# A change to a kernel

A Trainium2 kernel in raw Bass. Each change is traced through the code before it is run; then its result is given, and at the end why.

## The inputs

From the reference program:

~~~python
D_MODEL = 1024
BATCH = 1
SEQ = 256
DEPTH = 2
HEAD_DIM = 64
N_HEADS_SB = 8
N_HEADS_MOBA = 8
W_SB = N_HEADS_SB * HEAD_DIM
W_MOBA = N_HEADS_MOBA * HEAD_DIM
N_BRANCH = 2
IN_COLS = 3 * W_SB + 3 * W_MOBA + N_BRANCH * D_MODEL
SB_Q_BLOCK = 128
MOBA_BLOCK = 256
MOBA_TOPK = 3
MOBA_Q_CHUNK = 16
REL_BUCKETS = 32
REL_MAX_DIST = 128
D_FF = 3584
N_EXPERTS = 8
TOP_K = 2
D_FF_EXPERT = 3584
N_DENSE = (DEPTH + 1) // 2
N_MOE = DEPTH // 2
N_MOD = 6
EPS = 1e-6
NEG_INF = -1e30
kernel_name = 'hybrid_stickbreak_moba_moe_block'
_drawn_inputs = setup_inputs
def setup_inputs(seed: int = 0) -> dict:
    key = jax.random.key(seed)
    ks = jax.random.split(key, 20)
    f32 = jnp.float32
    def w(k, shape, fan_in, mult=1.0):
        return jax.random.normal(k, shape, f32) * (mult * fan_in ** -0.5)
    def gain(k, shape):
        return 1.0 + 0.05 * jax.random.normal(k, shape, f32)
    return {
        'x': jax.random.normal(ks[0], (BATCH, SEQ, D_MODEL), f32),
        'c': jax.random.normal(ks[1], (BATCH, D_MODEL), f32),
        'w_mod': w(ks[2], (DEPTH, D_MODEL, N_MOD * D_MODEL), D_MODEL, 0.5),
        'b_mod': 0.01 * jax.random.normal(ks[3], (DEPTH, N_MOD * D_MODEL), f32),
        'g_mix_pre': gain(ks[4], (DEPTH, D_MODEL)),
        'g_mix_post': gain(ks[5], (DEPTH, D_MODEL)),
        'g_ffn_pre': gain(ks[6], (DEPTH, D_MODEL)),
        'g_ffn_post': gain(ks[7], (DEPTH, D_MODEL)),
        'w_in': w(ks[8], (DEPTH, D_MODEL, IN_COLS), D_MODEL),
        'w_proj_sb': w(ks[9], (DEPTH, W_SB, D_MODEL), W_SB),
        'w_proj_moba': w(ks[10], (DEPTH, W_MOBA, D_MODEL), W_MOBA),
        'w_out': w(ks[11], (DEPTH, D_MODEL, D_MODEL), D_MODEL),
        'rel_bias': 0.5 * jax.random.normal(ks[12], (REL_BUCKETS, N_HEADS_MOBA), f32),
        'w1_dense': w(ks[13], (N_DENSE, D_MODEL, D_FF), D_MODEL),
        'w3_dense': w(ks[14], (N_DENSE, D_MODEL, D_FF), D_MODEL),
        'w2_dense': w(ks[15], (N_DENSE, D_FF, D_MODEL), D_FF),
        'w_router': w(ks[16], (N_MOE, D_MODEL, N_EXPERTS), D_MODEL),
        'w1_moe': w(ks[17], (N_MOE, N_EXPERTS, D_MODEL, D_FF_EXPERT), D_MODEL),
        'w3_moe': w(ks[18], (N_MOE, N_EXPERTS, D_MODEL, D_FF_EXPERT), D_MODEL),
        'w2_moe': w(ks[19], (N_MOE, N_EXPERTS, D_FF_EXPERT, D_MODEL), D_FF_EXPERT),
    }
def setup_inputs(seed=0):
    import zlib
    import numpy as np
    out = dict(_drawn_inputs(seed))
    spreads = {}
    factors = {}
    for name, (base, spread) in spreads.items():
        noise = np.random.default_rng([zlib.crc32(name.encode()), seed]).standard_normal(out[name].shape)
        drawn = base * np.exp(spread * noise) if base else spread * noise
        out[name] = __import__('jax').numpy.asarray(drawn.astype(out[name].dtype))
    for name, factor in factors.items():
        out[name] = (out[name] * factor).astype(out[name].dtype)
    return out
~~~

## The kernel

This version passes the check below. Parts that the changes do not touch are left out, as marked.

~~~python
from contextlib import ExitStack
import concourse.bass as bass
from concourse import mybir
F32 = mybir.dt.float32
F32R = mybir.dt.float32r
I32 = mybir.dt.int32
ALU = mybir.AluOpType
ACT = mybir.ActivationFunctionType
AX = mybir.AxisListType.X
P = 128
D = 1024
KC = D // P
S = 256
C = S // P
DH = 64
HEADS = 8
DEPTH = 2
NB = 512
UNIT = 2048
FF = 3584
FBLK = FF // NB
E = 8
# ... lines 23 to 26 left out
MIX_UNITS = 28
# ... lines 28 to 30 left out
LEAD = 2
MODS = 48
# ... lines 33 to 35 left out
NEG = -1e30
# ... lines 37 to 40 left out
MOE0 = MIX1 + MIX_UNITS
# ... lines 42 to 66 left out
def build(nc, x_d, c_d, mod_units, b_mod, g_rows, pre_units,
          rel_bias, w_router, moe_units, onehot_d, dist_scratch, xn_rows, y_rows, out_d):
    with ExitStack() as ctx:
        def sb(name, shape, dt=F32):
            return ctx.enter_context(nc.sbuf_tensor(name, shape, dt))
        def sem(name):
            return ctx.enter_context(nc.semaphore(name))
# ... lines 74 to 82 left out
        wide = sb("wide", [P, 2 * C * D])
        gates = wide[:].rearrange("p (c n) -> p c n", c=C)
        xn = wide[:, 0:C * D].rearrange("p (c n) -> p c n", c=C)
# ... lines 86 to 88 left out
        gat = vals[:, 1, 0, 0:S].rearrange("p (c s) -> p c s", c=C)
        h32e = vals[:, 0, :, :].rearrange("p c n -> p (c n)").rearrange("p (k t) -> p k t", k=KC)
        qk = sb("qk", [P, 4 * 4 * S])
        qkT = qk[:].rearrange("p (b c t) -> p b c t", b=4, c=4)
        merged = qk[:, 0:C * D].rearrange("p (c n) -> p c n", c=C)
# ... lines 94 to 106 left out
        bias = sb("bias", [P, HEADS, S])
        gate = sb("gate", [P, D])
        eb = sb("eb", [P, 2, 384])
# ... lines 110 to 117 stand in the diff
        nonesR = sb("nonesR", [P, P], F32R)
        modT = sb("modT", [P, DEPTH * MODS])
        nones = sb("nones", [P, P])
# ... lines 121 to 126 left out
        ids = sb("ids", [P, E])
        rank = sb("rank", [P, E])
        ss = sb("ss", [P, 8])
        rstd = sb("rstd", [P, 8])
        nhalf = sb("nhalf", [P, 8])
        A = sb("A", [P, KC])
# ... lines 133 to 135 left out
        rt = at[:, 1, 0:192].rearrange("p (n c e) -> p n c e", n=12, c=C)
# ... lines 137 to 143 left out
        jrow = sb("jrow", [P, ITEMS])
        wpair = sb("wpair", [P, 2, C])
        rpair = sb("rpair", [P, 2, C])
# ... lines 147 to 152 stand in the diff
        relx = qk[0:BUCKETS + 1, 2690:2690 + HEADS]
        distb = qk[0:HEADS, 2700:2700 + 384]
        ps = ctx.enter_context(nc.psum_tensor("ps", [P, 8, NB], F32))
        bank = [ps[:, i, :] for i in range(8)]
        def hidden_half(b):
            return slice(4 * (b % 2), 4 * (b % 2) + 4)
# ... lines 159 to 183 left out
        const = sem("const")
        onepass = sem("onepass")
# ... lines 186 to 192 left out
        dve_link = sem("dve_link")
        pool_link = sem("pool_link")
        sq_done = sem("sq_done")
        rstd_done = sem("rstd_done")
        xn_done = sem("xn_done")
# ... lines 198 to 224 left out
        gd_done = sem("gd_done")
        gps_done = sem("gps_done")
        gate_sb = sem("gate_sb")
# ... lines 228 to 233 stand in the diff
        gh_done = sem("gh_done")
        gl_done = sem("gl_done")
        yp_done = sem("yp_done")
# ... lines 237 to 244 left out
        mem_done = sem("mem_done")
        pos_done = sem("pos_done")
# ... lines 247 to 249 left out
        gath_done = sem("gath_done")
        tokid_set = sem("tokid_set")
        rows_out = sem("rows_out")
# ... lines 253 to 255 left out
        h32e_done = sem("h32e_done")
        ehi_done = sem("ehi_done")
        elo_done = sem("elo_done")
        yg_done = sem("yg_done")
# ... lines 260 to 293 left out
        def split_hi(act, s, r=0, halves=(0, 1)):
            if 0 in halves:
                act.wait_ge(raw_full[slot(s)], dma_value(s, r))
                wait_at_least(act, unit_used, freed(s, r))
            for h in halves:
                part = slice(h * D, (h + 1) * D)
                nc.scalar.activation(whi[:, home(s), part], raw[:, slot(s), part], ACT.Copy).then_inc(hi_done, 1)
        def split_lo(dve, s, r=0, halves=(0, 1)):
            if 0 in halves:
                wait_at_least(dve, unit_used, freed(s, r))
            for h in halves:
                part = slice(h * D, (h + 1) * D)
                dve.wait_ge(hi_done, splits(s, r) * 2 + (h + 1))
                nc.vector.tensor_tensor(wlo[:, home(s), part], raw[:, slot(s), part],
                                        whi[:, home(s), part].bitcast(F32), ALU.subtract).then_inc(lo_done, 1)
# ... lines 309 to 321 left out
        SH = [0, 24, 48, 72]
# ... lines 323 to 329 left out
        NEXT = [None, FFN0, MIX1, MOE0]
# ... lines 331 to 415 left out
        def _(act):
            def first_norm():
# ... lines 418 to 430 left out
                for k in range(KC):
# ... lines 432 to 434 left out
                    nc.scalar.activation(hhi[:, k, :], h32[:, k, :], ACT.Identity, scale=A[:, k:k + 1],
                                         bias=modT[:, k:k + 1]).then_inc(hhi_done, 1)
                    if k > 1:
                        act.wait_ge(hlo_done, k - 1)
                    nc.scalar.activation(eb[:, k % 2, 0:S], h32[:, k, :], ACT.Identity, scale=A[:, k:k + 1],
                                         bias=modT[:, k:k + 1]).then_inc(eb_done, 1)
            def square_y(q, i):
                c, half = divmod(i, 2)
                cols = slice(half * NB, (half + 1) * NB)
                if q == 1:
                    act.wait_ge(yadd_done, 4 * (FBLK - 1) + i + 1)
                else:
                    y_product(act, q, i)
                if i == 0:
                    act.wait_ge(rstd_done, C * (q + 1))
                    act.wait_ge(at_done, 16 * (q // 2 + 1))
                if 4 * q + i:
                    act.wait_ge(ysq_done, 4 * q + i)
                scr = eb[:].rearrange("p a n -> p (a n)")[:, 0:NB]
                nc.scalar.activation(scr, yacc[:, c, cols] if q == 1 else bank[Y_BANK[q][i]], ACT.Square,
                                     scale=1.0 / 32, accum_out=ss[:, i:i + 1]).then_inc(ysq_done, 1)
            def square_x(n, c):
                act.wait_ge(x_done, C * (n - 1) + c + 1)
                act.wait_ge(sq_done, C * (n - 1) + c + 1)
                scr = at2[:].rearrange("p a b n -> p (a b n)")[:, 0:D]
                nc.scalar.activation(scr, x[:, c, :], ACT.Square, scale=1.0 / 32, accum_out=ss[:, 4 + c:5 + c])\
                    .then_inc(sq_done, 1)
            def hidden_a(n, c):
                act.wait_ge(xT_done, 4 * n + 2 * c + 1)
                if n == 3:
                    nc.scalar.activation(h32[:, 0:4, c * P:(c + 1) * P],
                                         bank[T_BANK[n][c]].rearrange("p (k t) -> p k t", k=4), ACT.Copy).then_inc(h32a, 4)
                    return
                if c == 0:
                    act.wait_ge(ab_done, AB[n] + 1)
                for k in range(4):
                    nc.scalar.activation(h32[:, k, c * P:(c + 1) * P], bank[T_BANK[n][c]][:, k * P:(k + 1) * P],
                                         ACT.Identity, scale=A[:, k:k + 1],
                                         bias=modT[:, SH[n] + k:SH[n] + k + 1]).then_inc(h32a, 1)
            def hidden_hi(n, c, half):
                cs = slice(c * P, (c + 1) * P)
# ... lines 476 to 498 stand in the diff
                split_hi(act, s0 + 1, halves=(1,))
# ... lines 500 to 508 stand in the diff
                    j = ORDER[l][i]
                    if l == 0 and i < 3:
# ... lines 511 to 520 left out
                    if j in (0, 1, 3, 4):
                        b = [0, 1, None, 2, 3][j]
                        nc.scalar.activation(qk[:, b * D:(b + 1) * D].rearrange("p (i n) -> p i n", i=2), src, ACT.Copy,
                                             scale=DH ** -0.5 if b % 2 == 0 else 1.0).then_inc(blk_evac, 1)
                    elif j in (2, 5):
                        nc.scalar.activation(vals[:, j // 4, :, :], src, ACT.Copy).then_inc(blk_evac, 1)
# ... lines 527 to 529 left out
                def after_scores(p):
                    z = ps[:, 4 + 2 * (p % 2):6 + 2 * (p % 2), 0:384]
                    if p < 4:
# ... lines 533 to 536 left out
                        nc.scalar.activation(eb[:], eb[:], ACT.Exp, scale=-1.0).then_inc(sb_exp1, 1)
                        act.wait_ge(sb_exp1, pair + 1)
                        nc.scalar.activation(eb[:], eb[:], ACT.Ln, bias=1.0).then_inc(sb_ln, 1)
                        return
                    for s in range(2):
# ... lines 542 to 545 left out
                        nc.scalar.activation(eb[:, s, S:384], eb[:, s, S:384], ACT.Exp,
                                             bias=nmx[:, 2 * s + 1:2 * s + 2],
# ... lines 548 to 614 left out
            def ffn_ghi(n, t, c, out):
                act.wait_ge(gT_done, t * n + (base_of[n] + c + 1))
                nc.scalar.activation(out, bank[6 + c][:].rearrange("p (k t) -> p k t", k=4),
                                     ACT.Copy).then_inc(gh_done, 1)
# ... lines 619 to 626 left out
            nc.scalar.activation(h32[:].rearrange("p k t -> p (k t)")[:, 0:D], x[:, 0, :], ACT.Square,
                                 scale=1.0 / 32, accum_out=ss[:, 0:1]).then_inc(sq_done, 1)
# ... lines 629 to 646 left out
            for t in range(1, FBLK):
                for j in range(6):
                    if j == 5:
                        ffn_ghi(2, t, 0, dense_hidden(t, 0))
                    split_hi(act, FFN0 + 4 + 6 * (t - 1) + j + LEAD)
                    if j == 1:
                        ffn_silu(2, t, FFN0 + 4 + 6 * (t - 1) + 2)
                    if j == 5:
# ... lines 655 to 667 stand in the diff
                    src = bank[2 + half][:, (k % 4) * P:(k % 4 + 1) * P]
                    nc.scalar.activation(h32e[:, k, :], src, ACT.Identity, scale=A[:, k:k + 1],
                                         bias=modT[:, SH[3] + k:SH[3] + k + 1]).then_inc(h32e_done, 1)
            def expert_hi(item, half):
                ks = slice(4 * half, 4 * half + 4)
# ... lines 673 to 680 stand in the diff
            def sums(p, half):
                nc.scalar.activation(yrow[:, half * NB:(half + 1) * NB], bank[4 + half], ACT.Copy).then_inc(yrow_done, 1)
            def item(n, p=None):
                if p is None:
                    for j in range(4):
                        if j:
                            split_hi(act, MOE0 + j + LEAD)
# ... lines 688 to 730 left out
        def _(dve):
            links = [0]
            def link(ins):
                links[0] += 1
                ins.then_inc(dve_link, 1)
                dve.wait_ge(dve_link, links[0])
            def normed(n, c):
                dve.wait_ge(rstd_done, C * n + c + 1)
                nc.vector.tensor_scalar(xn[:, c, :], x[:, c, :], rstd[:, c:c + 1], None, ALU.mult).then_inc(xn_done, 1)
# ... lines 740 to 761 left out
            def coefficients(n):
                dve.wait_ge(mod_done, 2 * SH_SC_UNITS[n])
                link(nc.vector.tensor_tensor(modT[:, SH[n]:SH[n] + 16], modT[:, SH[n]:SH[n] + 16],
                                             colsM[:, SH[n]:SH[n] + 16], ALU.add))
                nc.vector.scalar_tensor_tensor(A[:], modT[:, SC[n]:SC[n] + KC], 1.0,
                                               colsB[:, G_PRE[n]:G_PRE[n] + KC], ALU.add, ALU.mult)\
                    .then_inc(ab_done, 1)
            def hidden_b(n, c):
                dve.wait_ge(xT_done, 4 * n + 2 * c + 2)
                if n == 3:
                    nc.vector.tensor_copy(h32[:, 4:KC, c * P:(c + 1) * P],
                                          bank[T_BANK[n][c] + 1].rearrange("p (k t) -> p k t", k=4)).then_inc(h32b, 4)
                    return
                dve.wait_ge(ab_done, AB[n] + 1)
                for k in range(4, KC):
                    nc.vector.tensor_scalar(h32[:, k, c * P:(c + 1) * P],
                                            bank[T_BANK[n][c] + 1][:, (k - 4) * P:(k - 3) * P], A[:, k:k + 1],
                                            modT[:, SH[n] + k:SH[n] + k + 1], ALU.mult, ALU.add).then_inc(h32b, 1)
            def hidden_lo(n, c, half):
                cs = slice(c * P, (c + 1) * P)
                ks = slice(4 * half, 4 * half + 4)
                dve.wait_ge(hhi_done, HI[n] + 2 * c + half + 1)
                if half:
                    dve.wait_ge(h32b, KC * (n - 1) + 4 * (c + 1))
                nc.vector.tensor_tensor(hlo[:, ks, cs], h32[:, ks, cs], hhi[:, ks, cs].bitcast(F32),
                                        ALU.subtract).then_inc(hlo_done, 1)
            def gated_y(q, i):
                c, half = divmod(i, 2)
                cols = slice(half * NB, (half + 1) * NB)
                dve.wait_ge(gate_sb, 2 * (q + 1))
                if q == 1:
                    dve.wait_ge(yadd_done, 4 * (FBLK - 1) + i + 1)
                else:
                    dve.wait_ge(ysq_done, 4 * q + i + 1)
                nc.vector.tensor_tensor(merged[:, c, cols], yacc[:, c, cols] if q == 1 else bank[Y_BANK[q][i]],
                                        gate[:, cols], ALU.mult).then_inc(yg_done, 1)
            def residual(q, c):
                dve.wait_ge(yg_done, 4 * q + 2 * c + 2)
# ... lines 800 to 805 stand in the diff
                y_product(dve, 1, i)
                dve.wait_ge(yadd_done, 4 * (FBLK - 1) + i)
                nc.vector.tensor_tensor(yacc[:, c, cols], yacc[:, c, cols], bank[Y_BANK[1][i]], ALU.add)\
# ... lines 809 to 817 stand in the diff
                gated_y(q, 0)
# ... lines 819 to 858 stand in the diff
                dve.wait_ge(ab_done, AB[3] + 1)
                def wide(v):
                    return v.rearrange("p (k e) -> p k e", e=1).broadcast_to([P, KC, E])
                link(nc.vector.tensor_tensor(wrA[:], wr[:], wide(modT[:, SH[3]:SH[3] + KC]), ALU.mult))
                link(nc.vector.tensor_reduce(wsum[:], wrA[:].rearrange("p k e -> p e k"), AX, ALU.add))
                nc.vector.tensor_tensor(wrA[:], wr[:], wide(A[:]), ALU.mult).then_inc(wsum_done, 1)
            def gate_diag(q):
                dve.wait_ge(mod_done, 2 * GT_UNITS[q])
                link(nc.vector.tensor_tensor(gcol[:], modT[:, GT[q]:GT[q] + KC], colsM[:, GT[q]:GT[q] + KC], ALU.add))
                link(nc.vector.tensor_tensor(gcol[:], gcol[:], colsB[:, G_POST[q]:G_POST[q] + KC], ALU.mult))
                for k in range(KC):
                    nc.vector.tensor_scalar(gdiag[:, k * P:(k + 1) * P], ident[:], gcol[:, k:k + 1], None, ALU.mult)\
                        .then_inc(gd_done, 1)
# ... lines 872 to 875 left out
            def mixer(l):
                base = MIX1 if l else MIX0
                q = 2 * l
                def after_scores(p):
                    at_p = at2[:, p % 2, :, :]
                    for s in range(2):
                        z = bank[4 + 2 * (p % 2) + s]
                        if p < 4:
                            dve.wait_ge(sb_ln, 4 * l + p + 1)
                            nc.vector.scalar_tensor_tensor(at_p[:, s, :], z[:, 0:384], 0.0, eb[:, s, :], ALU.max,
                                                           ALU.add).then_inc(sb_sum, 1)
                        else:
# ... lines 888 to 891 left out
                            nc.vector.tensor_tensor(eb[:, s, 0:S], z[:, 0:S], bias[:, h, ::-1], ALU.add)\
                                .then_inc(dve_link, 1)
# ... lines 894 to 999 left out
            def dense_add(t, c, units):
                for half in range(2):
# ... lines 1002 to 1007 left out
                    nc.vector.tensor_tensor(yacc[:, c, cols], yacc[:, c, cols], bank[(0 if c else 4) + half][:],
                                            ALU.add).then_inc(yadd_done, 1)
            base_of = {2: FFN_BASE[0], 1: FFN_BASE[1]}
            nc.vector.memset(ones[:], 1.0).then_inc(const, 1)
            nc.vector.memset(nones[:], -1.0).then_inc(const, 1)
            nc.vector.memset(posI[:], -1.0).then_inc(const, 1)
            nc.vector.memset(wI[:], 0.0).then_inc(const, 1)
            dve.wait_ge(const, 9)
            link(nc.vector.tensor_scalar(rank[:], ids[:], 1.0 / 16, None, ALU.mult))
            dve.wait_ge(x_in[1], 16)
            nc.vector.scalar_tensor_tensor(h32[:].rearrange("p k t -> p (k t)")[:, D:2 * D], x[:, 1, :], 1.0 / D, x[:, 1, :],
                                           ALU.mult, ALU.mult, accum_out=ss[:, 1:2]).then_inc(sq1_done, 1)
# ... lines 1020 to 1027 stand in the diff
            first_norm()
            mixer(0)
            transition(0)
            for c in range(C):
# ... lines 1032 to 1036 left out
                nc.vector.tensor_tensor(hid[:, c, :], silu[:, c, :], bank[2 + c][:], ALU.mult).then_inc(g_done, 1)
# ... lines 1038 to 1040 left out
            for t in range(FBLK - 1):
                s0 = FFN0 + 4 + 6 * t
                for j in range(6):
# ... lines 1044 to 1050 left out
                    if t == 2 and j == 5:
                        gate_diag(1)
                    if t == 3 and j in (1, 2):
                        gate_take(1, j - 1)
                if t < FBLK - 2:
# ... lines 1056 to 1080 stand in the diff
                links[0] += 1
# ... lines 1082 to 1091 stand in the diff
            nc.vector.scalar_tensor_tensor(posI[:, :, 0:E], bank[5][:, 0:C * E].rearrange("p (c e) -> p c e", c=C), 1.0,
                                           mem, ALU.add, ALU.mult).then_inc(cur_done, 1)
            def slots_of(src):
                for c in range(C):
                    nc.vector.tensor_scalar(gat[:, c, :], iota[:], src[:, c:c + 1], None, ALU.is_equal)\
# ... lines 1097 to 1101 left out
                slots_of(cur[:, 0, :])
            def expert_lo(item, half):
                ks = slice(4 * half, 4 * half + 4)
# ... lines 1105 to 1115 stand in the diff
            link(nc.vector.tensor_tensor(w2, ex, w1, ALU.mult))
            link(nc.vector.tensor_tensor(comb, oh1, wide8(w1), ALU.mult))
# ... lines 1118 to 1126 stand in the diff
            def token_rows():
                work = at2[:, 1, 0, 0:5 * C * ITEMS].rearrange("p (n c i) -> p n c i", n=5, c=C)
                valid, row, low, high, junk = (work[:, i, :, :] for i in range(5))
                far = float(2 ** 16)
                place = posI[:, :, 0:ITEMS]
                link(nc.vector.tensor_scalar(valid, place, 1.0, None, ALU.is_ge))
                link(nc.vector.scalar_tensor_tensor(valid, place, float(P), valid, ALU.is_le, ALU.mult))
# ... lines 1134 to 1205 left out
            def last_gated(c):
                for half in range(2):
                    cols = slice(half * NB, (half + 1) * NB)
                    dve.wait_ge(comb_add, 2 * c + half + 1)
                    nc.vector.tensor_tensor(merged[:, c, cols], first_rows[:, c, cols], gate[:, cols], ALU.mult)\
                        .then_inc(yg_done, 1)
# ... lines 1212 to 1219 left out
            dve.wait_ge(yg_done, 16)
            dve.wait_ge(ry_done, 8)
            for half in range(2):
                cols = slice(half * NB, (half + 1) * NB)
                nc.vector.scalar_tensor_tensor(x[:, 1, cols], merged[:, 1, cols], rstd[:, 5:6], x[:, 1, cols], ALU.mult,
                                               ALU.add).then_inc(x_done, 1)
        @block.gpsimd
        def _(pool):
            links = [0]
            def link(ins):
                links[0] += 1
                ins.then_inc(pool_link, 1)
                pool.wait_ge(pool_link, links[0])
            nc.gpsimd.memset(relx, NEG).then_inc(relx_set, 1)
            nc.gpsimd.iota(tokid[:], pattern=[[P, C]], base=0, channel_multiplier=1,
                           allow_small_or_imprecise_dtypes=True).then_inc(tokid_set, 1)
            nc.gpsimd.iota(iota[:], pattern=[[1, P]], base=1, channel_multiplier=0,
                           allow_small_or_imprecise_dtypes=True).then_inc(const, 1)
            nc.gpsimd.iota(ids[:], pattern=[[1, E]], base=0, channel_multiplier=0,
# ... lines 1239 to 1246 stand in the diff
            pool.wait_ge(pool_link, links[0])
            def select(tile, op, step, channel, base, fill):
# ... lines 1249 to 1256 stand in the diff
                else:
                    link(nc.gpsimd.tensor_scalar(src, src, EPS, None, ALU.add))
                nc.gpsimd.tensor_tensor(rstd[:, at_col:at_col + 1], src, nhalf[:, 0:1], ALU.pow).then_inc(done, 1)
            def first_norm():
                for c in range(C):
                    pool.wait_ge(sq1_done if c else sq_done, 1)
                    inv_rms(rstd_done, ss[:, c:c + 1], c)
            def transition(q):
                n = q + 1
                for c in range(C):
                    pool.wait_ge(ysq_done, 4 * q + 2 * c + 2)
                    if c == 0 and q:
                        pool.wait_ge(x_done, C * q)
                    inv_rms(ry_done, ss[:, 2 * c:2 * c + 1], 4 + c, ss[:, 2 * c + 1:2 * c + 2])
                    pool.wait_ge(sq_done, C * n + c)
                    if c == 0:
                        pool.wait_ge(xn_done, C * n)
                    inv_rms(rstd_done, ss[:, 4 + c:5 + c], c)
            def last_norm():
                pool.wait_ge(x_done, C * 3)
# ... lines 1277 to 1279 left out
            def keep_earlier(p, s, fill_done):
                select(at2[:, p % 2, s, 0:P], ALU.is_gt, 1, -1, 0, 0.0)
                select(at2[:, p % 2, s, S:384], ALU.is_gt, 1, -1, 0, 0.0).then_inc(fill_done, 1)
# ... lines 1283 to 1292 left out
            def extra_items():
                pos, comb = posI[:, :, 0:E], rt[:, 6, :, :]
# ... lines 1295 to 1350 left out
            pool.wait_ge(xn_done, C * 4)
            pool.wait_ge(yrow_free, over * 16 + E * 16)
            pool.wait_ge(spare_set, over + E)
            nc.gpsimd.tensor_tensor(spare[:], tokid[:, 0:1], tokid[:, 1:2], ALU.add).then_inc(spare_set, 1)
# ... lines 1355 to 1367 left out
            nc.gpsimd.tensor_tensor(first_rows, first_rows, second_rows, ALU.add).then_inc(ysum_done, 1)
            last_norm()
        @block.tensor
        def _(pe):
# ... lines 1372 to 1379 left out
                return hi, lo
            def use(s, r=0):
                pe.wait_ge(lo_done, splits(s, r) * 2 + 1)
# ... lines 1383 to 1395 stand in the diff
                                                  rows_of[:, c, kk * P:(kk + 1) * P], ident[:])
                    ins.then_inc(xT_done, 1)
            def rows_half(s, a_hi, a_lo, kcs, out, first, last, c, between=None):
                w_hi, w_lo = unit(s, NB)
                cs = slice(c * P, (c + 1) * P)
# ... lines 1401 to 1417 left out
            def phase_start(n, banks, added=0):
                s0 = NEXT[n]
                for c in range(C):
                    for j in range(4):
# ... lines 1422 to 1432 left out
                            ins = rows_half(s0 + j, hhi, hlo, 4 * (j % 2), bank[banks[j] + c], j == 2, j % 2 == 1, c,
                                            between if (c, j) == (0, 3) else None)
                        if c:
# ... lines 1436 to 1444 stand in the diff
                base = MIX1 if l else MIX0
                def rows_step(s, a_hi, a_lo, kcs, banks, first, last, between=None):
                    w_hi, w_lo = unit(s, NB)
                    for c in range(C):
                        cs = slice(c * P, (c + 1) * P)
# ... lines 1450 to 1457 left out
                def columns_step(s, kh, b2, between):
                    w_hi, w_lo = unit(s, NB)
                    for cc in range(4):
                        out = bank[b2 + cc // 2][:, (cc % 2) * S:(cc % 2 + 1) * S]
                        cols = slice(cc * P, (cc + 1) * P)
                        for k in range(4):
                            if cc == 0 and k == 2:
                                rest(s)
                            kk = 4 * kh + k
# ... lines 1467 to 1491 left out
                def scores(p):
                    if p == 0:
                        pe.wait_ge(onepass, 2)
                    for s in range(2):
# ... lines 1496 to 1501 left out
                        if p < 4:
                            nc.tensor.matmul(z[:, 0:S], kT[:, 0:P], qT, start=True, stop=True)
                            nc.tensor.matmul(z[:, S:384], kT[:, P:S], qT[:, P:S], start=False, stop=True,
                                             skip_group_check=True).then_inc(z_done, 1)
# ... lines 1506 to 1509 left out
                def arguments(p):
                    for s in range(2):
                        z = bank[4 + 2 * (p % 2) + s]
                        if p < 4:
                            pe.wait_ge(lm_split, 8 * l + 2 * p + s + 1)
                            for part in (lm_hi[:, s, :], lm_lo[:, s, :]):
                                nc.tensor.matmul(z[:, 0:384], lowerR[:], part, start=False, stop=True,
                                                 skip_group_check=True)
# ... lines 1518 to 1717 left out
            def expert_down(s, r, part, b, first=False, last=False):
# ... lines 1719 to 1721 left out
                for k in range(2):
                    if k:
                        rest(s, r)
                    kk = 2 * part + k
# ... lines 1726 to 1772 left out
            pe.wait_ge(gate_sb, 6)
            def keep_busy(count):
                for i in range(count):
# ... lines 1776 to 1804 stand in the diff
                for k in range(4):
                    kk = 4 * half + k
                    ins = nc.tensor.transpose(bank[2 + half][:, k * P:(k + 1) * P], rows[:, kk * P:(kk + 1) * P], ident[:])
                ins.then_inc(gath_done, 1)
            def slot_tokens(n):
                pe.wait_ge(gat_done, n * 2 + 4)
                for c in range(C):
# ... lines 1812 to 1820 stand in the diff
                    t = n * FBLK + b
                    apart = p is None and b == 0
                    s0 = MOE0 if apart else BLOCK0 + 6 * b
# ... lines 1824 to 1912 left out
        halves = _tiles(w_in[:, UNIT:], 512, NB).transpose(1, 0, 2, 3).reshape(-1, P, UNIT)
# ... lines 1914 to 1955 left out
    rows = nc.dram_tensor("xn_rows", (S, D), F32, kind="Internal").ap()
# ... lines 1957 to 1960 left out
~~~

## The check

Each version is built for the chip and then run in the instruction-level simulator with its race detector on. The run must end, and the outputs must be finite and agree with the reference within bounds. A version can fail by a data race, a semaphore race, a deadlock, NaN or inf, wrong values, a read of memory that it has not written, or a refusal by the build. The simulator fills memory that was never written with NaN and refuses most reads of bytes that still belong to an earlier tile.

## Change 1, to the kernel above

~~~diff
--- before.py
+++ after.py
@@ -110,8 +110,8 @@
         at2 = sb("at2", [P, 2, 2, 384])
         at = at2[:, 0, :, :]
         ident = sb("ident", [P, P])
-        upper = sb("upper", [P, P])
-        lower = sb("lower", [P, P])
+        upper = at2[:, 0, 0, 0:P]
+        lower = at2[:, 0, 0, P:2 * P]
         ones = sb("ones", [P, P])
         iota = sb("iota", [P, P])
         lowerR = sb("lowerR", [P, P], F32R)
@@ -147,6 +147,11 @@
         ipair = sb("ipair", [P, 2 * C], mybir.dt.uint32)
         idx = sb("idx", [P, 1], mybir.dt.uint32)
         spare = sb("spare", [P, 1])
+        top8 = sb("top8", [P, C, E])
+        idx8 = sb("idx8", [P, C, E], mybir.dt.uint32)
+        memR = sb("memR", [P, C, E], F32R)
+        upperR = sb("upperR", [P, P], F32R)
+        onesR = sb("onesR", [P, P], F32R)
         rowsM = qk[0:DEPTH * MODS, 2048:2048 + P]
         rowsB = qk[0:64, 2176:2176 + P]
         onehot = qk[0:BUCKETS + 1, 2304:2304 + DIST]
@@ -228,6 +233,7 @@
         ysq_done = sem("ysq_done")
         ry_done = sem("ry_done")
         x_done = sem("x_done")
+        xh_done = sem("xh_done")
         silu_done = sem("silu_done")
         g_done = sem("g_done")
         gT_done = sem("gT_done")
@@ -476,23 +482,37 @@
                 act.wait_ge(h32b if half else h32a, KC * (n - 1) + 4 * (c + 1))
                 ks = slice(4 * half, 4 * half + 4)
                 nc.scalar.activation(hhi[:, ks, cs], h32[:, ks, cs], ACT.Copy).then_inc(hhi_done, 1)
+            def router_transition():
+                square_y(2, 0)
+                square_y(2, 1)
+                split_hi(act, MOE0, halves=(0,))
+                square_x(3, 0)
+                split_hi(act, MOE0, halves=(1,))
+                square_y(2, 2)
+                hidden_a(3, 0)
+                square_y(2, 3)
+                hidden_a(3, 1)
+                square_x(3, 1)
+                act.wait_ge(rstd_done, C * 4)
+                nc.scalar.activation(xn[:, 1, :], x[:, 1, :], ACT.Copy, scale=rstd[:, 1:2]).then_inc(xn_done, 1)
+                for c in range(C):
+                    act.wait_ge(xn_done, C * 3 + c + 1)
+                    act.dma_start(xn_rows[c * P:(c + 1) * P, :], xn[:, c, :]).then_inc(rows_out, 16)
+                split_hi(act, MOE0 + 1)
             def transition(q):
                 n = q + 1
-                s0 = NEXT[n] + (n < 3)
+                s0 = NEXT[n] + 1
                 square_y(q, 0)
                 square_y(q, 1)
                 split_hi(act, s0, halves=(0,))
                 square_x(n, 0)
-                if n == 3:
-                    hidden_a(n, 0)
                 split_hi(act, s0, halves=(1,))
                 split_hi(act, s0 + 1, halves=(0,))
                 if q != 1:
                     square_y(q, 2)
-                if n < 3:
-                    hidden_a(n, 0)
-                    hidden_hi(n, 0, 0)
-                    hidden_hi(n, 0, 1)
+                hidden_a(n, 0)
+                hidden_hi(n, 0, 0)
+                hidden_hi(n, 0, 1)
                 if q == 1:
                     square_y(q, 2)
                 square_y(q, 3)
@@ -500,9 +520,8 @@
                 split_hi(act, s0 + 2)
                 square_x(n, 1)
                 hidden_a(n, 1)
-                if n < 3:
-                    hidden_hi(n, 1, 0)
-                    hidden_hi(n, 1, 1)
+                hidden_hi(n, 1, 0)
+                hidden_hi(n, 1, 1)
             def mixer(l):
                 base = MIX1 if l else MIX0
                 def block_out(i):
@@ -655,13 +674,15 @@
                         ffn_ghi(2, t, 1, dense_hidden(t, 1))
             transition(1)
             mixer(1)
-            transition(2)
-            for c in range(C):
-                act.wait_ge(xn_done, C * 3 + c + 1)
-                act.dma_start(xn_rows[c * P:(c + 1) * P, :], xn[:, c, :]).then_inc(rows_out, 16)
+            router_transition()
             act.wait_ge(rexp_in, 1)
             nc.scalar.activation(rt[:, 9, :, 0], rt[:, 8, :, 0], ACT.Exp).then_inc(rexp, 1)
             nc.scalar.preload_act_table_set("silu_and_others")
+            def first_tokens(half):
+                act.wait_ge(gath_done, half + 1)
+                for k in range(4 * half, 4 * half + 2):
+                    nc.scalar.activation(h32e[:, k, :], bank[2 + 2 * half][:, (k % 2) * P:(k % 2 + 1) * P], ACT.Identity,
+                                         scale=A[:, k:k + 1], bias=modT[:, SH[3] + k:SH[3] + k + 1]).then_inc(h32e_done, 1)
             def tokens(item, half):
                 act.wait_ge(gath_done, item * 2 + (half + 1))
                 for k in range(4 * half, 4 * half + 4):
@@ -673,8 +694,9 @@
                 act.wait_ge(h32e_done, item * KC + (4 * half + 4))
                 nc.scalar.activation(hhi[:, ks, 0:P], h32e[:, ks, :], ACT.Copy).then_inc(ehi_done, 1)
             for half in range(2):
-                tokens(0, half)
+                first_tokens(half)
                 expert_hi(0, half)
+            split_hi(act, MOE0 + LEAD)
             act.wait_ge(zero_set, 1)
             act.dma_start(y_rows[(E - 1) * P:ITEMS * P, :].rearrange("(i p) d -> p i d", p=P),
                           first_rows[:, 0:1, :].broadcast_to([P, EXTRA + 1, D])).then_inc(zero_out, 16)
@@ -800,6 +822,26 @@
                 dve.wait_ge(ry_done, C * q + c + 1)
                 nc.vector.scalar_tensor_tensor(x[:, c, :], merged[:, c, :], rstd[:, 4 + c:5 + c], x[:, c, :],
                                                ALU.mult, ALU.add).then_inc(x_done, 1)
+            def residual_half(half):
+                cols = slice(half * NB, (half + 1) * NB)
+                dve.wait_ge(yg_done, 4 * 2 + 4)
+                dve.wait_ge(ry_done, C * 2 + 2)
+                nc.vector.scalar_tensor_tensor(x[:, 1, cols], merged[:, 1, cols], rstd[:, 5:6], x[:, 1, cols], ALU.mult,
+                                               ALU.add).then_inc(x_done if half else xh_done, 1)
+            def router_transition():
+                gated_y(2, 0)
+                gated_y(2, 1)
+                residual(2, 0)
+                gate_diag(3)
+                split_lo(dve, MOE0, halves=(0,))
+                gated_y(2, 2)
+                hidden_b(3, 0)
+                normed(3, 0)
+                gated_y(2, 3)
+                for half in range(2):
+                    residual_half(half)
+                hidden_b(3, 1)
+                split_lo(dve, MOE0, halves=(1,))
             def last_add(i):
                 c, half = divmod(i, 2)
                 cols = slice(half * NB, (half + 1) * NB)
@@ -809,9 +851,8 @@
                     .then_inc(yadd_done, 1)
             def transition(q):
                 n = q + 1
-                s0 = NEXT[n] + (n < 3)
-                if n < 3:
-                    coefficients(n)
+                s0 = NEXT[n] + 1
+                coefficients(n)
                 if q == 1:
                     last_add(0)
                     last_add(1)
@@ -819,40 +860,27 @@
                 gated_y(q, 1)
                 residual(q, 0)
                 split_lo(dve, s0, halves=(0,))
-                if n == 3:
-                    hidden_b(n, 0)
                 normed(n, 0)
                 split_lo(dve, s0, halves=(1,))
-                if n < 3:
-                    hidden_b(n, 0)
+                hidden_b(n, 0)
                 if q != 1:
                     gated_y(q, 2)
-                if n < 3:
-                    hidden_lo(n, 0, 0)
-                    hidden_lo(n, 0, 1)
+                hidden_lo(n, 0, 0)
+                hidden_lo(n, 0, 1)
                 if q == 1:
                     last_add(2)
                     last_add(3)
-                if n < 3:
-                    split_lo(dve, s0 + 1, halves=(0,))
+                split_lo(dve, s0 + 1, halves=(0,))
                 if q == 1:
                     gated_y(q, 2)
                 gated_y(q, 3)
-                if n < 3:
-                    split_lo(dve, s0 + 1, halves=(1,))
+                split_lo(dve, s0 + 1, halves=(1,))
                 residual(q, 1)
-                if n < 3:
-                    split_lo(dve, s0 + 2)
-                    normed(n, 1)
-                    hidden_b(n, 1)
-                else:
-                    split_lo(dve, s0 + 1, halves=(0,))
-                    hidden_b(n, 1)
-                    split_lo(dve, s0 + 1, halves=(1,))
-                    normed(n, 1)
-                if n < 3:
-                    hidden_lo(n, 1, 0)
-                    hidden_lo(n, 1, 1)
+                split_lo(dve, s0 + 2)
+                normed(n, 1)
+                hidden_b(n, 1)
+                hidden_lo(n, 1, 0)
+                hidden_lo(n, 1, 1)
             def router_weights():
                 coefficients(3)
                 dve.wait_ge(wr_in, 16)
@@ -1020,8 +1048,8 @@
             dve.wait_ge(x_in[0], 16)
             for c in range(C):
                 normed(0, c)
-            for whole, part in ((lower, lowerR), (nones, nonesR)):
-                nc.vector.tensor_copy(part[:], whole[:]).then_inc(onepass, 1)
+            for whole, part in ((lower, lowerR), (nones[:], nonesR), (upper, upperR), (ones[:], onesR)):
+                nc.vector.tensor_copy(part[:], whole).then_inc(onepass, 1)
             dve.wait_ge(cols_ps, 2)
             nc.vector.tensor_copy(colsM[:], bank[4][:, 0:DEPTH * MODS]).then_inc(cols_sb, 1)
             nc.vector.tensor_copy(colsB[:], bank[4][:, P:P + 64]).then_inc(cols_sb, 1)
@@ -1056,25 +1084,18 @@
                     dense_add(t, 0, s0 + 6)
             transition(1)
             mixer(1)
-            transition(2)
-            cand, oh1, oh2, t5, comb, mem = (rt[:, i, :, :] for i in (1, 2, 3, 4, 6, 7))
-            m1, m2, i1, w1, w2 = (rt[:, 10, :, i:i + 1] for i in range(5))
+            router_transition()
+            oh1, oh2, t5, comb = (rt[:, i, :, :] for i in (2, 3, 4, 6))
+            mem = memR[:].bitcast(F32)
+            m1, m2 = (top8[:, :, i:i + 1] for i in range(2))
+            w1, w2 = (rt[:, 10, :, i:i + 1] for i in range(2))
             dlt = rt[:, 8, :, 0:1]
             ex = rt[:, 9, :, 0:1]
             cnt = rt[:, 11, 0, :]
             lg = rt[:, 5, :, :]
             def wide8(v):
                 return v.broadcast_to([P, C, E])
-            rank8 = rank[:].rearrange("p (a e) -> p a e", a=1).broadcast_to([P, C, E])
-            def first_of_largest(values, top, onehot_out):
-                link(nc.vector.tensor_reduce(top, values, AX, ALU.max))
-                for c in range(C):
-                    links[0] += 1
-                    nc.vector.scalar_tensor_tensor(cand[:, c, :], values[:, c, :], top[:, c, :], rank[:], ALU.is_lt,
-                                                   ALU.add).then_inc(dve_link, 1)
-                dve.wait_ge(dve_link, links[0])
-                link(nc.vector.tensor_reduce(i1, cand, AX, ALU.min))
-                link(nc.vector.tensor_tensor(onehot_out, rank8, wide8(i1), ALU.is_equal))
+            ids8 = ids[:].rearrange("p (a e) -> p a e", a=1).broadcast_to([P, C, E])
             dve.wait_ge(lg_done, 1)
             dve.wait_ge(rstd_done, C * 4)
             for c in range(C):
@@ -1082,10 +1103,19 @@
                 nc.vector.scalar_tensor_tensor(lg[:, c, :], bank[4][:, c * E:(c + 1) * E], rstd[:, c:c + 1], off[:], ALU.mult,
                                                ALU.add).then_inc(dve_link, 1)
             dve.wait_ge(dve_link, links[0])
-            first_of_largest(lg, m1, oh1)
-            link(nc.vector.scalar_tensor_tensor(t5, oh1, NEG, lg, ALU.mult, ALU.add))
-            first_of_largest(t5, m2, oh2)
-            nc.vector.tensor_tensor(mem, oh1, oh2, ALU.add).then_inc(mem_done, 1)
+            for c in range(C):
+                links[0] += 1
+                nc.vector.max(top8[:, c, :], lg[:, c, :]).then_inc(dve_link, 1)
+            for c in range(C):
+                dve.wait_ge(dve_link, links[0] - 1 + c)
+                nc.vector.max_index(idx8[:, c, :], top8[:, c, :], lg[:, c, :]).then_inc(dve_link, 1)
+            links[0] += C
+            dve.wait_ge(dve_link, links[0])
+            for i, chosen in enumerate((oh1, oh2)):
+                links[0] += 1
+                nc.vector.tensor_tensor(chosen, ids8, wide8(idx8[:, :, i:i + 1]), ALU.is_equal).then_inc(dve_link, 1)
+            dve.wait_ge(dve_link, links[0])
+            nc.vector.tensor_tensor(memR[:], oh1, oh2, ALU.add).then_inc(mem_done, 1)
             nc.vector.tensor_tensor(dlt, m2, m1, ALU.subtract).then_inc(rexp_in, 1)
             dve.wait_ge(mem_done, 1)
             dve.wait_ge(pos_done, 1)
@@ -1105,11 +1135,23 @@
                 dve.wait_ge(ehi_done, item * 2 + (half + 1))
                 nc.vector.tensor_tensor(hlo[:, ks, 0:P], h32e[:, ks, :], hhi[:, ks, 0:P].bitcast(F32), ALU.subtract)\
                     .then_inc(elo_done, 1)
+            def first_tokens(half):
+                dve.wait_ge(gath_done, half + 1)
+                for k in range(4 * half + 2, 4 * half + 4):
+                    nc.vector.tensor_scalar(h32e[:, k, :], bank[3 + 2 * half][:, (k % 2) * P:(k % 2 + 1) * P],
+                                            A[:, k:k + 1],
+                                            modT[:, SH[3] + k:SH[3] + k + 1], ALU.mult, ALU.add).then_inc(h32e_done, 1)
             dve.wait_ge(cur_done, 1)
             slots_of(posI[:, :, 0])
+            split_lo(dve, MOE0 + 1, halves=(0,))
+            first_tokens(0)
+            expert_lo(0, 0)
+            first_tokens(1)
+            split_lo(dve, MOE0 + 1, halves=(1,))
+            expert_lo(0, 1)
             dve.wait_ge(pos_done, 2)
             nc.vector.tensor_copy(cnt, bank[1][:, 0:E]).then_inc(cnt_sb, 1)
-            gate_diag(3)
+            split_lo(dve, MOE0 + LEAD, halves=(0,))
             dve.wait_ge(rexp, 1)
             link(nc.vector.tensor_scalar(w1, ex, 1.0, None, ALU.add))
             link(nc.vector.reciprocal(w1, w1))
@@ -1118,9 +1160,6 @@
             link(nc.vector.tensor_tensor(t5, oh2, wide8(w2), ALU.mult))
             link(nc.vector.tensor_tensor(comb, comb, t5, ALU.add))
             nc.vector.tensor_copy(wI[:, :, 1:E + 1], comb).then_inc(cnt_sb, 1)
-            expert_lo(0, 0)
-            split_lo(dve, MOE0 + LEAD, halves=(0,))
-            expert_lo(0, 1)
             split_lo(dve, MOE0 + LEAD, halves=(1,))
             for half in range(2):
                 gate_take(3, half)
@@ -1239,8 +1278,8 @@
                            allow_small_or_imprecise_dtypes=True).then_inc(const, 1)
             nc.gpsimd.iota(jrow[:], pattern=[[P, ITEMS]], base=-1, channel_multiplier=0,
                            allow_small_or_imprecise_dtypes=True).then_inc(yrow_free, 16)
-            for tile in (ident, upper, lower):
-                nc.gpsimd.memset(tile[:], {"ident": 0.0, "upper": 1.0, "lower": -1.0}[tile.name]).then_inc(pool_link, 1)
+            for tile, value in ((ident[:], 0.0), (upper, 1.0), (lower, -1.0)):
+                nc.gpsimd.memset(tile, value).then_inc(pool_link, 1)
                 links[0] += 1
             nc.gpsimd.memset(nhalf[:], -0.5).then_inc(pool_link, 1)
             links[0] += 1
@@ -1249,8 +1288,8 @@
                 return nc.gpsimd.affine_select(out=tile, in_=tile, compare_op=op, fill=fill, base=base,
                                                pattern=[[step, P]], channel_multiplier=channel)
             select(ident[:], ALU.not_equal, -1, 1, 0, 1.0).then_inc(const, 1)
-            select(upper[:], ALU.is_gt, 1, -1, 0, 0.0).then_inc(const, 1)
-            select(lower[:], ALU.is_ge, -1, 1, 0, 0.0).then_inc(const, 1)
+            select(upper, ALU.is_gt, 1, -1, 0, 0.0).then_inc(const, 1)
+            select(lower, ALU.is_ge, -1, 1, 0, 0.0).then_inc(const, 1)
             def inv_rms(done, src, at_col, *add):
                 if add:
                     link(nc.gpsimd.tensor_scalar(src, src, add[0], EPS, ALU.add, ALU.add))
@@ -1383,13 +1422,18 @@
             def rest(s, r=0):
                 pe.wait_ge(lo_done, splits(s, r) * 2 + 2)
             def transposes(n, c):
-                if n == 3:
-                    pe.wait_ge(x_done, C * 2 + c + 1)
-                else:
+                if n < 3:
                     pe.wait_ge(xn_done, C * n + c + 1)
+                elif c == 0:
+                    pe.wait_ge(x_done, C * 2 + 1)
                 rows_of = x if n == 3 else xn
                 first = T_BANK[n][c] if n else 2 * c
                 for half in range(2):
+                    if n == 3 and c:
+                        if half:
+                            pe.wait_ge(x_done, C * 2 + 2)
+                        else:
+                            pe.wait_ge(xh_done, 1)
                     for k in range(4):
                         kk = 4 * half + k
                         ins = nc.tensor.transpose(bank[first + half][:, k * P:(k + 1) * P],
@@ -1436,9 +1480,9 @@
                             ins.then_inc(unit_used, 1)
                         elif n == 1 and j % 2:
                             ins.then_inc(first_up, 1)
-            def gate_rows(q):
+            def gate_rows(q, halves=(0, 1)):
                 pe.wait_ge(gd_done, KC * (q + 1))
-                for half in range(2):
+                for half in halves:
                     nc.tensor.matmul(bank[GATE_BANK[q] + half][:], ones[:], gdiag[:, half * NB:(half + 1) * NB],
                                      start=True, stop=True).then_inc(gps_done, 1)
             def mixer(l):
@@ -1776,29 +1820,31 @@
                     nc.tensor.matmul(bank[2][:, 0:P], ones[:], nones[:], start=True, stop=True)
             for c in range(C):
                 if c:
-                    keep_busy(6)
+                    gate_rows(3, (0,))
                     transposes(3, c)
                 for k in range(KC):
                     pe.wait_ge(h32b if k >= 4 else h32a, KC * 2 + 4 * c + 4)
                     ins = nc.tensor.matmul(bank[4][:, c * E:(c + 1) * E], h32[:, k, c * P:(c + 1) * P], wrA[:, k, :],
                                            start=k == 0, stop=k == KC - 1)
             ins.then_inc(lg_done, 1)
+            gate_rows(3, (1,))
+            keep_busy(2)
             pe.wait_ge(tokid_set, 1)
             pe.wait_ge(mem_done, 1)
-            mem = rt[:, 7, :, :]
+            pe.wait_ge(onepass, 4)
             b5 = bank[5]
-            nc.tensor.matmul(b5[:, 0:E], upper[:], mem[:, 0, :], start=True, stop=True)
-            nc.tensor.matmul(b5[:, E:2 * E], ones[:], mem[:, 0, :], start=True, stop=False)
-            nc.tensor.matmul(b5[:, E:2 * E], upper[:], mem[:, 1, :], start=False, stop=True).then_inc(pos_done, 1)
-            nc.tensor.matmul(bank[1][:, 0:E], ones[:], mem[:, 0, :], start=True, stop=False)
-            nc.tensor.matmul(bank[1][:, 0:E], ones[:], mem[:, 1, :], start=False, stop=True).then_inc(pos_done, 1)
+            nc.tensor.matmul(b5[:, 0:C * E], upperR[:], memR[:].rearrange("p c e -> p (c e)"), start=True, stop=True)
+            nc.tensor.matmul(b5[:, E:2 * E], onesR[:], memR[:, 0, :], start=False, stop=True, skip_group_check=True)\
+                .then_inc(pos_done, 1)
+            nc.tensor.matmul(bank[1][:, 0:E], onesR[:], memR[:, 0, :], start=True, stop=False)
+            nc.tensor.matmul(bank[1][:, 0:E], onesR[:], memR[:, 1, :], start=False, stop=True).then_inc(pos_done, 1)
             def gather(item, half):
                 pe.wait_ge(gat_done, item * 2 + 2)
                 for k in range(4):
                     kk = 4 * half + k
                     for c in range(C):
-                        ins = nc.tensor.matmul(bank[2 + half][:, k * P:(k + 1) * P], xn[:, c, kk * P:(kk + 1) * P],
-                                               gat[:, c, :], start=c == 0, stop=c == C - 1)
+                        ins = nc.tensor.matmul(bank[2 + 2 * half + k // 2][:, (k % 2) * P:(k % 2 + 1) * P],
+                                               xn[:, c, kk * P:(kk + 1) * P], gat[:, c, :], start=c == 0, stop=c == C - 1)
                 ins.then_inc(gath_done, 1)
             def rows_T(item, half):
                 pe.wait_ge(rows_in, item * 16)
@@ -1812,9 +1858,9 @@
                     ins = nc.tensor.matmul(bank[7][:, S:S + 1], gat[:, c, :], tokid[:, c:c + 1], start=c == 0,
                                            stop=c == C - 1)
                 ins.then_inc(idx_ps, 1)
+            pe.wait_ge(xn_done, C * 4)
             for half in range(2):
                 gather(0, half)
-            gate_rows(3)
             def item(n, p=None):
                 r = n * FBLK
                 for b in range(FBLK):
~~~

### Trace

1. Hunks in order.
- `upper`/`lower` become views of `at2[:, 0, 0, 0:256]`. New tiles are `top8`, `idx8`, `memR`, `upperR`, `onesR`; new semaphore `xh_done`.
- ACT gets `router_transition`, which also writes `xn[:, 1, :]`, plus `first_tokens`. `split_hi(MOE0 + LEAD)` moves later.
- DVE gets `residual_half`, `router_transition`, an earlier `gate_diag(3)`, two more `onepass` copies, `max`/`max_index`, `first_tokens`, and `cnt` copied after `expert_lo(0, 1)`.
- Pool builds the masks through views.
- PE changes the waits of `transposes(3, c)`, splits `gate_rows(3)`, makes the position matmuls F32R, and gathers item 0 into banks 2 to 5.

2. Space. 2 × 512 bytes go; 64 + 64 + 64 + 512 + 512 = 1216 arrive. Growth is 192 bytes per partition.

3. Masks in `at2`. Are they complete before the copies and unharmed? `dve.wait_ge(const, 9)`: DVE gives 4 (`ones`, `nones`, `posI`, `wI`), Pool 2 iotas, selects 3, total 9. So all three selects are done. The printed first norm squares into `h32`, not `at2`. The mixer's `at_p` writes wait `sb_ln`, which follows, through ACT and PE, DVE's `lo_done` increments behind the copies, and `keep_earlier` works on `at_p` later. Closed on the printed lines; hidden early writers of `at2` are not judged.

4. `onepass` now reaches 4. `pe.wait_ge(onepass, 2)` still covers `lowerR` and `nonesR`, the first two copies of one FIFO engine; `pe.wait_ge(onepass, 4)` covers `upperR` and `onesR`.

5. Half residual. `residual_half(0)` waits `yg_done` 12 and `ry_done` 6, writes `x[:, 1, 0:512]` and raises `xh_done` to 1. Half 1 raises `x_done` to 6. PE's `transposes(3, 1)` half 0 reads kk 0..3, columns 0..511, after `xh_done`; half 1 reads the rest after `x_done` 6. `square_x(3, 1)` waits x_done 2·2+1+1 = 6, so it sees both halves.

6. Can the transition deadlock? `ry_done` 6 needs `ysq_done` 12, from `square_y(2, 3)`. On ACT that follows `hidden_a(3, 0)` (xT_done 13, from `x_done` 5) and `square_y(2, 2)`. DVE's `gated_y(2, 2)` needs ysq 11, available. `hidden_b(3, 0)` needs xT 14; `normed(3, 0)` needs rstd_done 7 from `sq_done` 6, set by `square_x(3, 0)` (wait 5, then 6). ACT's `hidden_a(3, 1)` needs xT 15, from `xh_done`, whose producers need nothing later on ACT. `hidden_b(3, 1)` needs 16, from `x_done` 6. PE's `gate_rows(3, (0,))` needs gd_done 32; `gate_diag(3)` precedes `gated_y(2, 2)` on DVE. No cycle.

7. `xn_done` now has two writers. Could ACT's increment stand for DVE's in `act.wait_ge(xn_done, 7)`? ACT's copy waits `rstd_done` 8, which needs `sq_done` 7, which needs `x_done` 6 from `residual_half(1)`. That DVE instruction stands behind `normed(3, 0)` in a queue the Trainium skill's PSUM page calls strict FIFO, and its update fires on completion, so the 7th increment is DVE's. The 8th is ACT's. PE gained `pe.wait_ge(xn_done, C * 4)` before the gathers, and the row DMAs wait 7 and 8.

8. ACT's `Copy` with `scale=rstd[:, 1:2]`: is an AP legal? The activation page of the Trainium skill gives scale as an immediate or a per-partition pointer. It says ids 128/129 get special operand handling without forbidding this form. `rstd[:, 1:2]` is ordered by `rstd_done` 8. Some residual risk.

9. `rt` is flat 384..575 of `at2`, inside `square_x`'s scratch 0..1023. The first `rt` write, `lg`, follows `dve.wait_ge(rstd_done, C * 4)`, hence `sq_done` 7. Safe. `top8` and `idx8` are outside.

10. Router. With links L after both maxes, `max_index` c=0 waits L−1 (first max complete) and c=1 waits L. Then links is L+2 and waited. Input width is 8, output uint32. `ids` holds 0..7; `is_equal` converts the integers, exact at this size. `mem_done` comes from `memR`, and `dve.wait_ge(mem_done, 1)` precedes the bitcast read.

11. Positions. The first matmul writes b5 columns 0..15 with start=True. The second, start=False, adds chunk 0's totals on columns 8..15, whose bits are set. The result is the old sum. The operands are 0 and 1, exact in F32R.

12. Gate rows. Does the early `gate_rows(3, (0,))` hit a bank still being read? `GATE_BANK`, `Y_BANK` and `T_BANK` are left out. On printed order half 0 follows `h32a`/`h32b` of c=0, thus the reads `square_y(2, 2)` and `gated_y(2, 2)`. Half 1 follows `x_done` 6 and all y reads. The split matches the order in which y banks 2 and 3 are freed, if those are the gate banks, which is a guess. Overlap with bank 1 or banks 4/5 cannot be tested. `gdiag`'s old readers are past: `gated_y` waits `gate_sb` 6.

13. Gather banks. Half 0 goes to banks 2 and 3, half 1 to 4 and 5. Bank 4's `lg` reads precede `mem_done`; bank 5's read precedes `slots_of` through `cur_done`, and PE waits `gat_done` 2. In `first_tokens`, ACT reads bank 2 then 4 (k 0,1 and 4,5), DVE reads 3 then 5 (k 2,3 and 6,7). While PE fills 4 and 5, the readers hold 2 and 3. `h32e_done` 4 is two from each; DVE's second half lies behind `expert_lo(0, 0)`, which waits `ehi_done` 1, so half 1 cannot fill half 0's count.

14. The `cnt` copy of bank 1 now follows `expert_lo(0, 1)`. Could item 0's first block overwrite bank 1? Its lines are left out. `split_lo(dve, MOE0 + LEAD, halves=(0,))` stands behind the copy, so anything using unit MOE0+2 is ordered after the read. Only use of bank 1 by units MOE0 or MOE0+1 would fail, and no printed line shows that.

15. Split order. ACT issues MOE0, MOE0+1, MOE0+2; DVE issues lo MOE0, MOE0+1, MOE0+2, in sequence, so `hi_done`/`lo_done` values stay right. ACT's `split_hi(MOE0 + LEAD)` stands behind `expert_hi(0, 1)`, which DVE feeds earlier. No cycle.

16. Weighing. No printed line yields a fault. The riskiest new access is ACT's write of `xn[:, 1, :]` beside DVE's `normed(3, 0)`, closed by `act.wait_ge(rstd_done, C * 4)` and PE's `xn_done` 8. What remains is the unseen bank tables, bank 1 around `cnt`, and unseen aliases of `gdiag`. A pass is expected.

Verdict before the run: it passes the check (chance of passing: 75 in 100).

### Result

The version passed the check. It also gave the right result on a Trainium2 chip.

## Why change 1 passed

A near version failed with a data race:

~~~text
RaceCondition: Single-core race (core 0)
READ(wide) without proper synchronization with prior op WRITE(wide) which is Activation instruction #433, but this READ is only synchronized with Activation instructions through #432.
Prior Instruction I-2214 : ACT Activation wait:S[rstd_done]>=8 out=[dt.float32@wide_set+1024:[[4096, 128], [1, 1024]]] in=[dt.float32@x_set+1024:[[2048, 128], [1, 1024]], 0, dt.float32@rstd_set+1:[[8, 128], [1, 1]], 0] func=ActivationFunctionType.Copy  update:S[xn_done]++1
[cut]
~~~

From that version to this one:

~~~diff
--- before.py
+++ after.py
@@ -1859,4 +1859,5 @@
                                            stop=c == C - 1)
                 ins.then_inc(idx_ps, 1)
+            pe.wait_ge(xn_done, C * 4)
             for half in range(2):
                 gather(0, half)
~~~

The easiest place to break was the second chunk of `xn`. Its writer moved from DVE's `normed(3, 1)` to ACT's `nc.scalar.activation(xn[:, 1, :], x[:, 1, :], ACT.Copy, scale=rstd[:, 1:2]).then_inc(xn_done, 1)`.

While DVE wrote it, the write stood ahead of `slots_of` in DVE's queue, so PE's `pe.wait_ge(gat_done, item * 2 + 2)` covered it. With ACT as writer that wait no longer does. DVE waits `rstd_done` 8, which is only the input of ACT's copy, and `mem_done`, `cur_done` and `gat_done` all follow from DVE and PE work.

The line that keeps it right is `pe.wait_ge(xn_done, C * 4)`, that is 8: ACT's copy raises the count from 7 to 8. The near version differs only by lacking this line. Its message names the prior write as Activation I-2214, with `wait:S[rstd_done]>=8`, output `wide_set+1024` and `update:S[xn_done]++1`, and says the read is synchronized only through #432, one short of #433. The message does not print the reader; it is likely a `gather(0, half)` matmul reading `xn[:, c, ...]`, since the added wait stands directly before those. The deciding rule comes from the code and the message: a wait on one producer's semaphore does not cover another engine's write, unless that producer had itself waited for the write.

The trace in hindsight. The forecast was right. Step 7 decided it: it counted DVE's increment as the 7th and ACT's as the 8th and cited the added PE wait before the gathers. Step 16 named the same write as the riskiest access and counted PE's `xn_done` 8 among what closes it. It did not spell out that `gat_done` had covered the old DVE write.

Steps 12 and 14 rested on left-out lines. "The split matches the order in which y banks 2 and 3 are freed" is a guess, as the bank tables are not printed; so is bank 1's safety during item 0. The simulator's pass settles for the checker that neither bank use conflicts, along with the hidden `at2` writers of step 3, but not the reason guessed for the split. Step 8's doubt about an AP scale on `Copy` is settled by the build, the simulator and the correct run on the chip.

To carry over. When a write moves to another engine, list every reader and check whether its wait was on the old engine's later work; each such reader must be ordered after the new engine's write, for instance by a wait that, directly or through a chain of waits, depends on the write's own increment or on one by later compute of the new engine.
